# A change to a kernel

A Trainium2 kernel in raw Bass. Each change is traced through the code before it is run; then its result is given, and at the end why.

## The inputs

From the reference program:

~~~python
D_MODEL = 1024
BATCH = 1
SEQ = 2048
DEPTH = 1
N_META = 16
RWKV_HEADS = 16
RWKV_HEAD_DIM = 64
RWKV_WIDTH = RWKV_HEADS * RWKV_HEAD_DIM
LORA_W = 64
LORA_A = 64
SB_HEADS = 16
SB_HEAD_DIM = 64
SB_WIDTH = SB_HEADS * SB_HEAD_DIM
SB_BLOCK = 128
N_BRANCH = 2
RWKV_SHIFT_COLS = 3 * RWKV_WIDTH + LORA_W + LORA_A
IN_SIZES = (RWKV_SHIFT_COLS, RWKV_WIDTH, SB_WIDTH, SB_WIDTH, SB_WIDTH, SB_WIDTH, N_BRANCH * D_MODEL)
IN_COLS = RWKV_SHIFT_COLS + RWKV_WIDTH + 4 * SB_WIDTH + N_BRANCH * D_MODEL
RMS_EPS = 1e-6
GN_EPS = 64e-5
L2_EPS = 1e-12
DECAY_SCALE = 0.6065306597126334
kernel_name = "hybrid_rwkv7_stickbreaking_gated_layer"
_drawn_inputs = setup_inputs
def setup_inputs(seed: int = 0) -> dict:
    key = jax.random.key(seed)
    ks = jax.random.split(key, 18)
    f32 = jnp.float32
    def nrm(k, shape, s):
        return jax.random.normal(k, shape, f32) * s
    return {
        "x": nrm(ks[0], (BATCH, SEQ, D_MODEL), 1.0),
        "meta_tokens": nrm(ks[1], (N_META, D_MODEL), 1.0),
        "pre_norm_g": 1.0 + nrm(ks[2], (DEPTH, D_MODEL), 0.05),
        "post_norm_g": 1.0 + nrm(ks[3], (DEPTH, D_MODEL), 0.05),
        "w_in": nrm(ks[4], (DEPTH, D_MODEL, IN_COLS), D_MODEL ** -0.5),
        "rwkv_mu": jax.random.uniform(ks[5], (DEPTH, RWKV_SHIFT_COLS), f32),
        "rwkv_w0": nrm(ks[6], (DEPTH, RWKV_WIDTH), 0.5),
        "rwkv_w_up": nrm(ks[7], (DEPTH, LORA_W, RWKV_WIDTH), 0.5 * LORA_W ** -0.5),
        "rwkv_a0": nrm(ks[8], (DEPTH, RWKV_WIDTH), 0.5),
        "rwkv_a_up": nrm(ks[9], (DEPTH, LORA_A, RWKV_WIDTH), 0.5 * LORA_A ** -0.5),
        "rwkv_k_k": 0.85 + nrm(ks[10], (DEPTH, RWKV_WIDTH), 0.05),
        "rwkv_k_a": 1.0 + nrm(ks[11], (DEPTH, RWKV_WIDTH), 0.05),
        "rwkv_r_k": nrm(ks[12], (DEPTH, RWKV_HEADS, RWKV_HEAD_DIM), 0.1),
        "rwkv_gn_g": 1.0 + nrm(ks[13], (DEPTH, RWKV_WIDTH), 0.05),
        "rwkv_gn_b": nrm(ks[14], (DEPTH, RWKV_WIDTH), 0.02),
        "w_proj_rwkv": nrm(ks[15], (DEPTH, RWKV_WIDTH, D_MODEL), RWKV_WIDTH ** -0.5),
        "w_proj_sb": nrm(ks[16], (DEPTH, SB_WIDTH, D_MODEL), SB_WIDTH ** -0.5),
        "w_out": nrm(ks[17], (DEPTH, D_MODEL, D_MODEL), D_MODEL ** -0.5),
    }
def setup_inputs(seed=0):
    import zlib
    import numpy as np
    out = dict(_drawn_inputs(seed))
    spreads = {}
    factors = {'rwkv_k_k': 7.411, 'rwkv_gn_b': 4.931}
    for name, (base, spread) in spreads.items():
        noise = np.random.default_rng([zlib.crc32(name.encode()), seed]).standard_normal(out[name].shape)
        drawn = base * np.exp(spread * noise) if base else spread * noise
        out[name] = __import__('jax').numpy.asarray(drawn.astype(out[name].dtype))
    for name, factor in factors.items():
        out[name] = (out[name] * factor).astype(out[name].dtype)
    return out
~~~

## The kernel

This version passes the check below. Parts that the changes do not touch are left out, as marked.

~~~python
from collections import namedtuple
from contextlib import ExitStack
import concourse.bass as bass
from concourse import mybir
ALU = mybir.AluOpType
ACT = mybir.ActivationFunctionType
F32 = mybir.dt.float32
F32R = mybir.dt.float32r
P = 128
D = 1024
SEQ = 2048
META = 16
HEADS = 16
DH = 64
PAIRS = HEADS // 2
KC = D // P
CHUNK = 64
PAD = CHUNK - META
TOK = PAD + META + SEQ
NCH = TOK // CHUNK
# ... lines 21 to 55 left out
def norm_phase(nc, sem, t, io, half):
    with ExitStack() as ctx:
# ... lines 58 to 64 left out
        pt = [ctx.enter_context(nc.psum_tensor(f"pt{b}{half.name}", [P, KC, P], F32)) for b in range(2)]
        s_ = lambda name: sem(f"n{half.name}_{name}")
        zeroed = s_("zeroed")
# ... lines 68 to 90 left out
        def _(act):
            def norm(n, b, m):
# ... lines 93 to 97 left out
                act.activation(std[b][0:m, :], ssum[b][0:m, :], ACT.Sqrt, scale=1.0 / D,
                               bias=t["eps"][0:m, 0:1]).then_inc(rooted, 1)
# ... lines 100 to 104 left out
        def _(pe):
            def turn(n, b, m):
# ... lines 107 to 109 left out
                for k in range(KC):
                    mm = pe.transpose(pt[b][:, k, 0:m], hn[b][0:m, k * P:(k + 1) * P], t["identity"][0:m, 0:m])
# ... lines 112 to 114 left out
        def _(dve):
# ... lines 116 to 122 left out
            def split(n, b, m, at):
# ... lines 124 to 126 left out
                for part in range(2):
                    ks = slice(4 * part, 4 * part + 4)
# ... lines 129 to 145 left out
def project_phase(nc, sem, t, io, scratch, half):
# ... lines 147 to 163 left out
    with ExitStack() as ctx:
# ... lines 165 to 183 left out
        bank = [ctx.enter_context(nc.psum_tensor(f"pp{b}{half.name}", [P, 512], F32)) for b in range(RING)]
        low_bank, up_bank, sum_bank = [ctx.enter_context(nc.psum_tensor(f"pa{b}{half.name}", [P, 512], F32)) for b in range(3)]
# ... lines 186 to 196 left out
        pool_go, sp_go = s_("pool_go"), s_("sp_go")
# ... lines 198 to 227 left out
        def _(sp):
# ... lines 229 to 235 left out
            def store_staged(k, j, name, row0):
                for g, (at, size) in enumerate(RG):
# ... lines 238 to 241 left out
                    src = stage[store_of(i)][:, 0:size]
# ... lines 243 to 260 left out
            with sp.Fori(0, PAIRS) as k:
                for j in range(BLOCKS):
# ... lines 263 to 285 left out
                    if j == BGR:
                        for g, (at, size) in enumerate(SG):
# ... lines 288 to 297 left out
                            dst = scratch["kb"][c:c + n, :, bass.ds(k, 1), :].rearrange("n p o c -> p n (o c)")
# ... lines 299 to 347 left out
        def _(pe):
            def dense(out, b, at, size):
                for c in range(KC):
                    pe.matmul(out, w_hi[b][:, c, :], t["hn_hi"][:, c, at:at + size], start=c == 0, stop=False)
                    pe.matmul(out, w_hi[b][:, c, :], t["hn_lo"][:, c, at:at + size], start=False, stop=False)
                    mm = pe.matmul(out, w_lo[b][:, c, :], t["hn_hi"][:, c, at:at + size], start=False, stop=c == KC - 1)
# ... lines 354 to 378 left out
            def centred_values(k, g, at, size):
# ... lines 380 to 384 left out
                for i, (p, width) in enumerate(pieces_of_group(size)):
                    mm = pe.matmul(up_bank[0:width, P * i:P * i + P], mix[2][:, at + p:at + p + width], t["centre"][:, :],
                                   start=True, stop=True)
                mm.then_inc(vt_pe, 1)
            def turned_values(k, g):
# ... lines 390 to 395 left out
                for i, (p, width) in enumerate(pieces_of_group(size)):
                    mm = pe.transpose(sum_bank[0:width, P * i:P * i + P], dv[:, at + p:at + p + width], t["identity"][:, :])
# ... lines 398 to 438 left out
        def _(act):
# ... lines 440 to 482 left out
            def to_stage(k, j, g, size, func):
# ... lines 484 to 487 left out
                dst = stage[s][:, 0:size]
# ... lines 489 to 668 left out
        def _(pool):
            def final_keys(k, g, at, size):
# ... lines 671 to 673 left out
                pool.sem_inc(pool_go, 1)
                pool.tensor_scalar(gain[:, at:at + size], rate[:, at:at + size], col(K_A),
                                   col(OMKA), ALU.mult, ALU.add).then_inc(gain_done, 1)
                now(pool, gain_done, k, g)
                mixes(pool, k, BK, g)
                pool.tensor_tensor(gain[:, at:at + size], gain[:, at:at + size], mix[1][:, at:at + size],
                                   ALU.mult).then_inc(kfin_done, 1)
# ... lines 681 to 683 left out
                pool.tensor_tensor(kb[:, chunks(at, size), 0, :], by_chunk(gain, at, size), grow[:, chunks(at, size), :],
                                   ALU.mult).then_inc(k_done, 1)
            def scaled_units(k, g, at, size):
                now(pool, kk_done, k, g)
                pool.tensor_tensor(rate[:, at:at + size], rate[:, at:at + size], unit[:, at:at + size],
                                   ALU.mult).then_inc(kka_done, 1)
# ... lines 690 to 694 left out
            for s in (gain_done, kfin_done, k_done, kka_done, dv_done):
                pool.sem_inc(s, G)
# ... lines 697 to 705 left out
GROUPS = QT // GROUP
# ... lines 707 to 716 left out
def rank(g):
    turn = g % (2 * GROUPS)
    return min(turn, 2 * GROUPS - 1 - turn)
# ... lines 720 to 759 left out
def attention_phase(nc, sem, t, io, scratch):
    order = attention_schedule()
    LAG, ZB, TB, KB, WB = 3, 2, 4, 4, 8
# ... lines 763 to 765 left out
    with ExitStack() as ctx:
# ... lines 767 to 785 left out
        const_in = sem("a_const_in")
# ... lines 787 to 790 left out
        half_done, total_done, y_done = sem("a_half"), sem("a_total"), sem("a_y")
        gate_in = [sem(f"a_gate_in{b}") for b in range(2)]
        y_sent = [sem(f"a_y_sent{b}") for b in range(2)]
        block = ctx.enter_context(nc.Block())
        def reach(eng, s, count):
            if count > 0:
                eng.wait_ge(s, count)
# ... lines 798 to 806 left out
        def _(sp):
            def load(head, first, last, qk_sem, v_sem):
                u = head % 2
                rows = slice(DH * head, DH * head + DH)
                low, high = slice(0, DH), slice(DH, P)
                qs = slice(P * first, P * last)
                k0 = P * first + (META if first else 0)
                ks, src = slice(k0, P * last + META), slice(PAD + k0, PAD + P * last + META)
                sp.dma_start(q_parts[u][low, qs].bitcast(F32), scratch["q_hi"][rows, qs]).then_inc(qk_sem, 16)
                sp.dma_start(q_parts[u][high, qs].bitcast(F32), scratch["q_lo"][rows, qs]).then_inc(qk_sem, 16)
                for part in (low, high):
                    sp.dma_start(k_high[u][part, ks].bitcast(F32), scratch["k_hi"][rows, src]).then_inc(qk_sem, 16)
                    sp.dma_start(k_low[u][part, ks].bitcast(F32), scratch["k_lo"][rows, src]).then_inc(qk_sem, 16)
                tiles = slice(first, last)
# ... lines 821 to 827 left out
            def load_gate(g):
                row, at = D + DH * head_of(g), 512 * rank(g)
                sp.dma_start(gate[g % 2][:, :], scratch["gates"][row:row + DH, at:at + 512]).then_inc(gate_in[g % 2], 16)
            def store_y(g):
                row, at = D + DH * head_of(g), 512 * rank(g)
                sp.dma_start(scratch["y"][row:row + DH, at:at + 512], y[g % 2][:, :]).then_inc(y_sent[g % 2], 16)
            sp.dma_start(hidden[:, :], io["hidden"]).then_inc(const_in, 16)
            for p, (first, last) in enumerate(FIRST_PARTS):
                load(0, first, last, qk_first[p], v_first[p])
            load_gate(0)
            load_gate(1)
            for g in range(GROUPS_ALL):
                sp.wait_ge(y_done, g + 1)
                store_y(g)
                if g + 2 < GROUPS_ALL:
                    load_gate(g + 2)
# ... lines 844 to 849 left out
            for b in range(2):
                sp.wait_ge(y_sent[b], 16 * (GROUPS_ALL // 2))
        @block.tensor
        def _(pe):
# ... lines 854 to 876 left out
            def turn(g, kt, num):
# ... lines 878 to 881 left out
                for r in range(seen_by(g, kt), GROUP):
                    qt = GROUP * rank(g) + r
                    src = place(g, qt) + at
                    mm = pe.transpose(turned[num % TB][0:size, P * r:P * r + P], kept[g % 2][:, src:src + size],
                                      t["identity"][:, :])
                mm.then_inc(turn_done, 1)
# ... lines 888 to 899 left out
            def values(pair):
# ... lines 901 to 906 left out
                for step in range(2):
                    for mine in left:
                        if step < len(mine):
                            out, lhs, rhs, start, stop, final = mine[step]
                            mm = pe.matmul(out, lhs, rhs, start=start, stop=stop, skip_group_check=True)
                            if final:
                                mm.then_inc(value_done, 1)
# ... lines 914 to 921 left out
            for e in order:
                if e[0] == "logits":
                    logits(*e[1:])
                else:
                    turn(*e[1:])
# ... lines 927 to 930 left out
        def _(act):
            for e in finishing(order, last_values, LAG):
                if e[0] == "logits":
# ... lines 934 to 936 left out
                    act.activation(keep[num % KB][:, 0:size], z[num % ZB][:, 0:size], ACT.Sigmoid,
                                   scale=-DH ** -0.5).then_inc(keep_done, 1)
                elif e[0] == "values":
# ... lines 940 to 944 left out
                    act.copy(w[num % WB][0:size, c0:512], turned[num % TB][0:size, c0:512]).then_inc(copied, 1)
                else:
# ... lines 947 to 949 left out
                    act.copy(low_half[:, :], acc[g % 2][DH:P, :]).then_inc(half_done, 1)
        @block.vector
        def _(dve):
            dve.wait_ge(const_in, 16)
            for e in finishing(order, last_values, LAG):
                if e[0] == "logits":
# ... lines 956 to 965 left out
                    dst = kept[g % 2][:, end - size:end][:, ::-1]
                    if first:
                        dve.tensor_tensor_scan(dst, data, hidden[:, 512 - size:][:, ::-1], 1.0,
                                               ALU.mult, ALU.max).then_inc(scanned, 1)
                    else:
                        dve.tensor_tensor_scan(dst, data, data, kept[g % 2][:, end:end + 1],
                                               ALU.mult, ALU.bypass).then_inc(scanned, 1)
                elif e[0] == "sum":
                    g = e[1]
                    dve.wait_ge(half_done, g + 1)
                    reach(dve, y_done, g)
                    dve.tensor_tensor(total[:, :], acc[g % 2][0:DH, :], low_half[:, :], ALU.add).then_inc(total_done, 1)
                    dve.wait_ge(total_done, g + 1)
                    dve.wait_ge(gate_in[g % 2], 16 * (g // 2 + 1))
                    reach(dve, y_sent[g % 2], 16 * (g // 2))
                    dve.tensor_tensor(y[g % 2][:, :], total[:, :], gate[g % 2][:, :], ALU.mult).then_inc(y_done, 1)
LEVELS = [1, 2, 4, 8, 16, 32]
LAST = len(LEVELS) - 1
HP = PAIRS // 2
Programs = namedtuple("Programs", "sync tensor scalar vector gpsimd")
def rwkv_programs(nc, sem, t, io, scratch, tail):
    with ExitStack() as ctx:
        sb = lambda name, shape, dt=F32: ctx.enter_context(nc.sbuf_tensor(name, shape, dt))
        C = CHUNK
        grid = [P, PAIRS, C]
        tri, eye = sb("tri", [P, len(LEVELS), C]), sb("eye2", [P, C])
        full = [sb(f"full{h}", [P, P]) for h in range(2)]
# ... lines 993 to 996 left out
        scores = [[sb(f"scores{h}{b}", [P, PAIRS, P]) for b in range(3)] for h in range(2)]
        gg, bg = [sb(f"gg{b}", grid) for b in range(3)], [sb(f"bg{b}", grid) for b in range(3)]
        NT, off = sb("NT", grid), [sb(f"off{lv}", grid) for lv in range(len(LEVELS))]
        T2, X = sb("T2", [P, 2, 2, HP, C]), sb("X", [P, 2, HP, C])
        TT = [sb(f"TT{b}", grid) for b in range(3)]
        LV, R = sb("LV", grid), sb("R", grid)
        S, S_sum = [sb(f"S{b}", grid) for b in range(3)], sb("S_sum", grid)
        yc, y_out = [sb(f"yc{b}", grid) for b in range(3)], [sb(f"y_out{b}", grid) for b in range(3)]
        yc_sq, rstd = sb("yc_sq", grid), [sb(f"rstd{b}", grid) for b in range(3)]
        flip = ctx.enter_context(nc.psum_tensor("flip", [P, PAIRS, P], F32))
        even = ctx.enter_context(nc.psum_tensor("even", [P, PAIRS, P], F32))
# ... lines 1008 to 1014 stand in the diff
        ar_in, kb_in, v_in = [[sem(f"r_{x}_in{b}") for b in range(3)] for x in ("ar", "kb", "v")]
        gate_in, y_sent = [[sem(f"r_{x}{b}") for b in range(3)] for x in ("gate_in", "y_sent")]
        w_first_in, w_next_in = sem("r_w_first_in"), sem("r_w_next_in")
# ... lines 1018 to 1030 stand in the diff
        def x_bank(half):
            return even[:, HP * half:HP * half + HP, :].rearrange("p k c -> p (k c)")[:, 0:HP * C].rearrange(
                "p (k c) -> p k c", c=C)
        def p_bank(half):
            return odd[:, HP * half:HP * half + HP, :].rearrange("p k c -> p (k c)").rearrange(
                "p (a k c) -> p a k c", a=2, c=C)
        lv_bank = flip[:, HP:, :].rearrange("p k c -> p (k c)").rearrange("p (k c) -> p k c", c=C)
        var_bank = flip[:, 0:HP, :].rearrange("p k c -> p (k c)").rearrange("p (k c) -> p k c", c=C)
        def sync(sp):
            sp.dma_start(tri[:, :, :], io["tri"].rearrange("p (k c) -> p k c", c=C)).then_inc(s["const_in"], 16)
            sp.dma_start(full[0][:, :], io["full_even"]).then_inc(s["const_in"], 16)
            sp.dma_start(full[1][:, :], io["full_odd"]).then_inc(s["const_in"], 16)
            sp.dma_start(eye[:, :], io["eye2"]).then_inc(s["const_in"], 16)
            def load_keys(n, b):
                sp.dma_start(KB[b][:, :, :, :], scratch["kb"][bass.ds(n, 1)].rearrange("o p k c -> p (o k) c").rearrange(
                    "p k (a c) -> p k a c", a=2)).then_inc(kb_in[b], 16)
            def load_queries(n, b):
                sp.dma_start(AR[b][:, :, :, :], scratch["ar"][bass.ds(n, 1)].rearrange("o p k c -> p (o k) c").rearrange(
                    "p k (a c) -> p k a c", a=2)).then_inc(ar_in[b], 16)
            def load_values(n, b):
                v = scratch["v_tok"][bass.ds(C * n, C), :].rearrange("p (k h c) -> p k h c", h=2, c=DH)
                sp.dma_start(VU[b][DH:P, :, 0, :], v[:, :, 0, :]).then_inc(v_in[b], 16)
                sp.dma_start(VU[b][0:DH, :, 1, :], v[:, :, 1, :]).then_inc(v_in[b], 16)
            def load_gate(tile, name, m, b):
                sp.dma_start(tile[b][:, :, :], scratch[name][bass.ds(m - 1, 1)].rearrange(
                    "o p k c -> p (o k) c")).then_inc(gate_in[b], 16)
# ... lines 1057 to 1089 stand in the diff
                    sp.wait_ge(first_low, n - 1)
                    sp.dma_start(tail["w_raw"][n % 2][:, :], weight_rows(io, n)).then_inc(w_first_in if n == 2 else w_next_in, 16)
            for b in range(3):
                sp.sem_inc(y_sent[b], 16)
            load_keys(0, 0)
            load_queries(0, 0)
            load_values(0, 0)
            for c in range(AHEAD):
                if c < 2:
                    sp.dma_start(tail["w_raw"][c][:, :], weight_rows(io, c)).then_inc(w_first_in, 16)
                sp.dma_start(tail["y_raw"][c][:, :], y_tile(scratch, c)).then_inc(y_first_in, 16)
            walk(sp, body)
        def tensor(pe):
            def body(n, b, turn):
                b1, b2 = (b + 2) % 3, (b + 1) % 3
# ... lines 1105 to 1152 stand in the diff
                            mm = pe.matmul(chain[hs, k, :], TT[b1][hs, k, :], R[hs, k, :], start=True, stop=True)
                    mm.then_inc(s["u_pe"], 1)
# ... lines 1155 to 1178 stand in the diff
                def first_product(half):
# ... lines 1180 to 1186 stand in the diff
                            mm = pe.matmul(x_bank(half)[hs, k, :], off[0][hs, HP * half + k, :], eye[hs, :], start=True, stop=True)
                    mm.then_inc(s["x_pe"], 1)
                def product(lv, half):
                    reach(pe, "off_done", (LAST + 1) * n + lv + 1)
                    if lv == 1:
                        reach(pe, "x_out", 12 * n + half + 1)
# ... lines 1193 to 1199 stand in the diff
                            mm = pe.matmul(x_bank(half)[hs, k, :], off[lv][hs, HP * half + k, :], T2[hs, half, 0, k, :],
                                           start=True, stop=True)
                    mm.then_inc(s["x_pe"], 1)
                def advance(lv, half):
                    reach(pe, "x_out", 12 * n + 2 * lv + half + 1)
# ... lines 1205 to 1237 stand in the diff
        def scalar(act):
            def body(n, b, turn):
                b1, b2 = (b + 2) % 3, (b + 1) % 3
                if inside(n, 0):
                    reach(act, "kbt_pe", n + 1)
                    for half in range(2):
                        ks = slice(HP * half, HP * half + HP)
                        act.copy(KBt[b][:, ks, :, :].rearrange("p k h c -> p k (h c)"), flip[:, ks, :]).then_inc(s["kbt_out"], 1)
                    reach(act, "st_pe", n + 1)
# ... lines 1247 to 1278 stand in the diff
                    act.wait_ge(y_first_in, 16 * AHEAD)
                    act.copy(tail["y_hi"][n - 1][:, :], tail["y_raw"][n - 1][:, :]).then_inc(y_first_high, 1)
            walk(act, body)
# ... lines 1282 to 1296 stand in the diff
                    for half in range(2):
                        reach(dve, "x_pe", 12 * n + half + 1)
                        dve.tensor_tensor(T2[:, half, 0, :, :], x_bank(half), eye[:, :].unsqueeze(1).broadcast_to([P, HP, C]),
                                          ALU.add).then_inc(s["x_out"], 1)
                for lv in range(1, LAST + 1):
                    if inside(n, 0):
                        for half in range(2):
# ... lines 1304 to 1309 stand in the diff
                        reach(dve, "s_sum", n)
# ... lines 1311 to 1321 stand in the diff
                                      tail["first_hi"][:, n - 1, :].bitcast(F32), ALU.subtract).then_inc(first_low, 1)
                    dve.wait_ge(y_first_high, n)
                    dve.tensor_tensor(tail["y_lo"][n - 1][:, :], tail["y_raw"][n - 1][:, :],
                                      tail["y_hi"][n - 1][:, :].bitcast(F32), ALU.subtract).then_inc(y_first_low, 1)
            dve.memset(S[0][:, :, :], 0.0).then_inc(s["zeroed"], 1)
            dve.sem_inc(s["s_done"], 1)
            dve.wait_ge(s["const_in"], 64)
            walk(dve, body)
        def gpsimd(pool):
            def tt(out, a, b, op, name):
                pool.tensor_tensor(out, a, b, op).then_inc(s[name], 1)
            def body(n, b, turn):
                if inside(n, 0):
                    reach(pool, "nt_out", 2 * n + 2)
                    for lv in range(len(LEVELS)):
                        reach(pool, "x_pe", 12 * (n - 1) + 2 * lv + 2)
                        tt(off[lv][:, :, :], NT[:, :, :], tri[:, lv, :].unsqueeze(1).broadcast_to(grid), ALU.mult, "off_done")
                        if lv == 0:
                            reach(pool, "t_pe", 10 * n)
                            reach(pool, "off_done", (LAST + 1) * n + 1)
# ... lines 1342 to 1363 stand in the diff
            banks_free(eng)
            for name, count in (("off_done", len(LEVELS) * NCH), ("tt_init", NCH), ("var_pe", NCH - 1), ("s_done", NCH),
                                ("rstd_done", 2 * NCH - 2), ("y_done", NCH - 1)):
                reach(eng, name, count)
            for b in range(3):
                eng.wait_ge(y_sent[b], 16 + 16 * sum(1 for m in range(1, NCH) if m % 3 == b))
        def operands_ready(eng):
            eng.wait_ge(first_low, AHEAD)
            eng.wait_ge(y_first_low, AHEAD)
        def raw_weights_ready(eng):
# ... lines 1374 to 1379 left out
Y_SLOTS, M_SLOTS, G_SLOTS = 3, 4, KC
# ... lines 1381 to 1384 left out
def weight_rows(io, wi):
    part, k = divmod(wi, KC)
    src, row = ((io["w_proj"], D), (io["w_proj"], 0), (io["w_out"], 0))[part]
    return src[row + P * k:row + P * k + P, :]
# ... lines 1389 to 1407 left out
def tail_programs(nc, sem, t, io, out, scratch, tail, w_rest, mixed, chunks):
# ... lines 1409 to 1413 left out
    with ExitStack() as ctx:
# ... lines 1415 to 1421 left out
        bank = [ctx.enter_context(nc.psum_tensor(f"bb{b}", [P, GT], F32)) for b in range(KC)]
        w_in = [sem(f"b_w_in{b}") for b in range(2)]
        y_in = [sem(f"b_y_in{b}") for b in range(Y_SLOTS)]
        gate_in = [sem(f"b_gate_in{b}") for b in range(G_SLOTS)]
# ... lines 1426 to 1458 left out
        def split_mixed_high(act, n):
# ... lines 1460 to 1462 left out
            act.copy(m_hi[n % 2][:, :, :], m_raw[n % 2][:, :, :]).then_inc(m_high, 1)
# ... lines 1464 to 1477 left out
        def branch_sync(sp):
# ... lines 1479 to 1484 left out
            def load_gate(stage, m):
                row = (D if stage < S_STAGES else 0) + P * m
                at = GT * (stage % S_STAGES)
                if stage:
                    sp.wait_ge(sent[m], 16 * stage)
                sp.dma_start(gate[m][:, :], scratch["merge"][row:row + P, at:at + GT]).then_inc(gate_in[m], 16)
# ... lines 1491 to 1499 left out
            for i in range(STEPS):
# ... lines 1501 to 1509 left out
                if k in (6, 7):
                    for m in range(M_SLOTS * (k - 6), M_SLOTS * (k - 6) + M_SLOTS):
                        load_gate(stage, m)
# ... lines 1513 to 1519 left out
        def branch_scalar(act):
            def store(stage, m):
                at = GT * (stage % S_STAGES)
                if stage < S_STAGES:
                    act.wait_ge(gated, KC * stage + m + 1)
                else:
                    act.wait_ge(added, KC * (stage - S_STAGES) + m + 1)
                act.dma_start(scratch["mixed"][P * m:P * m + P, at:at + GT], gate[m][:, :]).then_inc(sent[m], 16)
            for i in range(STEPS):
                stage, k = divmod(i, KC)
                wi = split_at(i)
                if wi is not None:
# ... lines 1532 to 1538 left out
                    act.copy(parts(wi)[0], w_raw[wi % 2][:, :]).then_inc(w_high, 1)
                if i >= AHEAD:
# ... lines 1541 to 1546 left out
                    act.copy(y_hi[b][:, :], y_raw[b][:, :]).then_inc(y_high, 1)
                if k == 2 and 1 <= stage <= S_STAGES:
                    for m in range(KC):
                        store(stage - 1, m)
                if k in (3, 4) and stage > S_STAGES:
                    for m in range(M_SLOTS * (k - 3), M_SLOTS * (k - 3) + M_SLOTS):
                        store(stage - 1, m)
            for n in range(2):
                split_mixed_high(act, n)
            for m in range(KC):
                store(STAGES - 1, m)
        def branch_tensor(pe):
            banks_free(pe)
            operands_ready(pe)
            for i in range(STEPS):
# ... lines 1562 to 1569 left out
                for m in range(KC):
                    if k == 0 and stage:
                        pe.wait_ge(gated, KC * (stage - 1) + m + 1)
                    cols = slice(P * m, P * m + P)
                    pe.matmul(bank[m][:, :], hi[:, cols], y_hi[b][:, :], start=k == 0, stop=False)
                    pe.matmul(bank[m][:, :], hi[:, cols], y_lo[b][:, :], start=False, stop=False)
                    mm = pe.matmul(bank[m][:, :], lo[:, cols], y_hi[b][:, :], start=False, stop=k == KC - 1)
                    if k == KC - 1:
                        mm.then_inc(product, 1)
                    elif m == KC - 1:
                        mm.then_inc(chunk_used, 1)
        def branch_vector(dve):
            def mix(stage):
                for m in range(KC):
                    dve.wait_ge(product, KC * stage + m + 1)
                    dve.wait_ge(gate_in[m], 16 * (stage + 1))
                    dve.tensor_tensor(gate[m][:, :], bank[m][:, :], gate[m][:, :], ALU.mult).then_inc(gated, 1)
# ... lines 1587 to 1602 left out
        def branch_gpsimd(pool):
            for n in range(KC * S_STAGES):
# ... lines 1605 to 1607 left out
                pool.tensor_tensor(gate[m][:, :], gate[m][:, :], other[n % M_SLOTS][:, :], ALU.add).then_inc(added, 1)
    with ExitStack() as ctx:
# ... lines 1610 to 1618 left out
        acc = [ctx.enter_context(nc.psum_tensor(f"oo{b}", [P, D], F32)) for b in range(2)]
# ... lines 1620 to 1627 left out
        def output_sync(sp):
# ... lines 1629 to 1633 left out
            sp.dma_start(post_g[:, :], io["post_norm_g"].broadcast_to([P, D])).then_inc(g_in, 16)
# ... lines 1635 to 1640 left out
        def output_scalar(act):
            def norm(n):
                u = n % 2
                act.wait_ge(product_o, n + 1)
                act.activation(squares[:, :], acc[u][:, :], ACT.Square, accum_out=ssum[u][:, :]).then_inc(summed, 1)
                act.wait_ge(summed, n + 1)
                act.activation(std[u][:, :], ssum[u][:, :], ACT.Sqrt, scale=1.0 / D, bias=t["eps"][:, 0:1]).then_inc(rooted, 1)
            def store(n):
                act.wait_ge(added_o, n + 1)
                act.dma_start(out[P * n:P * n + P, :], result[n % 2][:, :]).then_inc(sent_o[n % 2], 16)
            for n in range(TILES):
# ... lines 1652 to 1654 left out
                if n:
                    store(n - 1)
            store(TILES - 1)
            for u in range(2):
                act.wait_ge(sent_o[u], 16 * (TILES // 2))
        def output_tensor(pe):
            for n in range(TILES):
# ... lines 1662 to 1665 left out
                for half in range(2):
                    if n < 2:
                        banks_mixed(pe, 2 * n + half)
                    cols = slice(512 * half, 512 * half + 512)
                    for k in range(KC):
                        dst = acc[u][:, cols]
                        hi, lo = weights(k, cols)
                        pe.matmul(dst, m_hi[u][:, k, :], hi, start=k == 0, stop=False)
                        pe.matmul(dst, m_hi[u][:, k, :], lo, start=False, stop=False)
                        mm = pe.matmul(dst, m_lo[u][:, k, :], hi, start=False, stop=k == KC - 1)
                mm.then_inc(product_o, 1)
        def output_vector(dve):
            def norm(n):
                u = n % 2
                dve.wait_ge(rooted, n + 1)
                dve.reciprocal(rinv[u][:, :], std[u][:, :]).then_inc(inverted, 1)
# ... lines 1682 to 1684 left out
                dve.scalar_tensor_tensor(normed[u][:, :], acc[u][:, :], rinv[u][:, 0:1], post_g[:, :], ALU.mult,
                                         ALU.mult).then_inc(scaled, 1)
# ... lines 1687 to 1774 left out
def kernel(x, meta_tokens, pre_norm_g, post_norm_g, w_in, rwkv_mu, rwkv_w0, rwkv_w_up, rwkv_a0, rwkv_a_up,
# ... lines 1776 to 1798 left out
    before, upto = j < i, j <= i
# ... lines 1800 to 1819 left out
    for name, a in {**given, **constants}.items():
        arrays["in_" + name] = np.ascontiguousarray(a)
        io[name] = nc.dram_tensor("in_" + name, a.shape, mybir.dt.from_np(a.dtype), kind="ExternalInput").ap()
# ... lines 1823 to 1826 left out
~~~

## The check

Each version is built for the chip and then run in the instruction-level simulator with its race detector on. The run must end, and the outputs must be finite and agree with the reference within bounds. A version can fail by a data race, a semaphore race, a deadlock, NaN or inf, wrong values, a read of memory that it has not written, or a refusal by the build. The simulator fills memory that was never written with NaN and refuses most reads of bytes that still belong to an earlier tile.

## Change 1, to the kernel above

~~~diff
--- before.py
+++ after.py
@@ -1008,7 +1008,7 @@
         odd = ctx.enter_context(nc.psum_tensor("odd", [P, PAIRS, P], F32))
         chain = ctx.enter_context(nc.psum_tensor("chain", grid, F32))
         y_bank = ctx.enter_context(nc.psum_tensor("y_bank", grid, F32))
-        names = """pe_go sp_go const_in zeroed kbt_pe kbt_out st_pe nt_out st_out off_done tt_init x_pe x_out t_pe t_out
+        names = """const_in zeroed kbt_pe kbt_out st_pe nt_out st_out off_done tt_init x_pe x_out t_pe t_out tt_out
             r_pe r_out u_pe u_even u_odd s_pe s_sum s_done lv_pe lv_out y_pe yc_out sq_out var_pe std_done rstd_done
             y_n1 y_n2 y_done"""
         s = {name: sem("r_" + name) for name in names.split()}
@@ -1018,13 +1018,11 @@
         y_first_in, y_next_in = sem("r_y_first_in"), sem("r_y_next_in")
         first_high, first_low, y_first_high, y_first_low = [sem("r_" + x) for x in (
             "first_high", "first_low", "y_first_high", "y_first_low")]
-        def go(pe):
-            pe.sem_inc(s["pe_go"], 1)
         def reach(eng, name, count):
             if count > 0:
                 eng.wait_ge(s[name], count)
         def walk(eng, body):
-            for n in range(NCH + 3):
+            for n in range(NCH + 4):
                 body(n, n % 3, n // 3)
         def inside(n, back, first=0):
             return first <= n - back < NCH
@@ -1057,33 +1055,31 @@
             def paced(n, lv):
                 if inside(n, 0):
                     reach(sp, "x_pe", 12 * n + 2 * lv + 1)
-                    sp.sem_inc(s["sp_go"], 1)
             def store(m, b):
                 reach(sp, "y_done", m)
-                sp.sem_inc(s["sp_go"], 1)
                 sp.dma_start(scratch["y"][0:D, bass.ds(C * m - C, C)].rearrange("(k p) c -> p k c", p=P),
                              y_out[b][:, :, :]).then_inc(y_sent[b], 16)
             def body(n, b, turn):
                 nb, gb = (b + 1) % 3, (b + 2) % 3
                 if inside(n, -1):
+                    reach(sp, "st_pe", n - 1)
+                    load_keys(n + 1, nb)
+                if inside(n, 2, 1):
+                    reach(sp, "y_done", n - 5)
+                    paced(n, 1)
+                    load_gate(gg, "gg", n - 2, nb)
+                    paced(n, 2)
+                    load_gate(bg, "bg", n - 2, nb)
+                if inside(n, -1):
                     reach(sp, "y_pe", n - 2)
                     if n == 2:
                         reach(sp, "s_pe", n - 1)
-                    sp.sem_inc(s["sp_go"], 1)
-                    load_keys(n + 1, nb)
-                    paced(n, 1)
+                    paced(n, 4)
                     load_queries(n + 1, nb)
-                    paced(n, 2)
+                    paced(n, 5)
                     load_values(n + 1, nb)
-                if inside(n, 1, 1):
-                    reach(sp, "y_done", n - 4)
-                    sp.sem_inc(s["sp_go"], 1)
-                    paced(n, 3)
-                    load_gate(gg, "gg", n - 1, gb)
-                    paced(n, 4)
-                    load_gate(bg, "bg", n - 1, gb)
-                if inside(n, 3, 1):
-                    store(n - 3, b)
+                if inside(n, 4, 1):
+                    store(n - 4, gb)
                 if 2 <= n < 2 + AHEAD:
                     sp.wait_ge(y_first_low, n - 1)
                     sp.dma_start(tail["y_raw"][n - 2][:, :], y_tile(scratch, n - 2 + Y_SLOTS)).then_inc(y_next_in, 16)
@@ -1105,48 +1101,49 @@
                 if inside(n, 0):
                     pe.wait_ge(kb_in[b], 16 * turn + 16)
                     reach(pe, "lv_out", n)
-                    reach(pe, "std_done", n - 3)
-                    go(pe)
+                    reach(pe, "std_done", n - 4)
                     for k in range(PAIRS):
                         mm = pe.transpose(flip[:, k, :], KB[b][:, k, :, :].rearrange("p a c -> p (a c)"), t["identity"][:, :])
                     mm.then_inc(s["kbt_pe"], 1)
                     pe.wait_ge(ar_in[b], 16 * turn + 16)
                     reach(pe, "x_out", 12 * n)
                     reach(pe, "t_out", 10 * n)
-                    go(pe)
+                    reach(pe, "tt_out", 8 * n)
                     for k in range(PAIRS):
                         for h, dst in ((0, even), (1, odd)):
                             hs = slice(DH * h, DH * h + DH)
                             mm = pe.matmul(dst[:, k, :], KB[b][hs, k, :, :].rearrange("p a c -> p (a c)"),
                                            AR[b][hs, k, :, :].rearrange("p a c -> p (a c)"), start=True, stop=True)
                     mm.then_inc(s["st_pe"], 1)
-                if inside(n, 2, 1):
+                def state_part():
                     reach(pe, "yc_out", n - 3)
-                    reach(pe, "u_even", n - 1)
-                    reach(pe, "u_odd", n - 1)
-                    go(pe)
                     for k in range(PAIRS):
                         for h in range(2):
                             hs = slice(DH * h, DH * h + DH)
                             pe.matmul(y_bank[hs, k, :], S[b2][hs, k, :], AR[b2][hs, k, 1, :], start=k == 0, stop=False,
                                       skip_group_check=True)
-                    for k in range(PAIRS):
+                def value_part(quarter):
+                    reach(pe, "u_even", n - 1)
+                    reach(pe, "u_odd", n - 1)
+                    for k in range(2 * quarter, 2 * quarter + 2):
                         for h in range(2):
                             hs = slice(DH * h, DH * h + DH)
                             mm = pe.matmul(y_bank[hs, k, :], VU[b2][:, k, h, :], scores[h][b2][:, k, C:], start=False,
                                            stop=k == PAIRS - 1, skip_group_check=True)
-                    mm.then_inc(s["y_pe"], 1)
+                    if quarter == 3:
+                        mm.then_inc(s["y_pe"], 1)
                 if inside(n, 1):
                     reach(pe, "s_done", n)
-                    go(pe)
                     for k in range(PAIRS):
                         for h in range(2):
                             hs = slice(DH * h, DH * h + DH)
                             mm = pe.matmul(chain[hs, k, :], AR[b1][hs, k, 0, :], S[b1][hs, k, :], start=True, stop=True)
                     mm.then_inc(s["r_pe"], 1)
+                if inside(n, 2, 1):
+                    state_part()
+                if inside(n, 1):
                     reach(pe, "r_out", n)
                     reach(pe, "t_out", 10 * n)
-                    go(pe)
                     for k in range(PAIRS):
                         for h in range(2):
                             hs = slice(DH * h, DH * h + DH)
@@ -1155,24 +1152,23 @@
                 def next_state():
                     reach(pe, "u_even", n)
                     reach(pe, "u_odd", n)
-                    go(pe)
                     for k in range(PAIRS):
                         for h in range(2):
                             hs = slice(DH * h, DH * h + DH)
                             mm = pe.matmul(chain[hs, k, :], KBt[b1][:, k, h, :], VU[b1][:, k, h, :], start=True, stop=True)
                     mm.then_inc(s["s_pe"], 1)
-                def own_values():
+                def own_values(quarter):
                     pe.wait_ge(v_in[b], 32 * turn + 32)
                     reach(pe, "kbt_out", 2 * n + 2)
                     reach(pe, "st_out", 2 * n + 2)
-                    go(pe)
-                    for k in range(PAIRS):
+                    for k in range(2 * quarter, 2 * quarter + 2):
                         for h in range(2):
                             us, hs = slice(DH * (1 - h), DH * (1 - h) + DH), slice(DH * h, DH * h + DH)
                             mm = pe.matmul(lv_bank[hs, k, :], scores[h][b][us, k, 0:C], VU[b][us, k, h, :], start=True, stop=True)
-                    mm.then_inc(s["lv_pe"], 1)
+                    if quarter == 3:
+                        mm.then_inc(s["lv_pe"], 1)
                 def variance():
-                    reach(pe, "sq_out", n - 2)
+                    reach(pe, "sq_out", n - 3)
                     if inside(n, 0):
                         reach(pe, "kbt_out", 2 * n + 1)
                     pe.matmul(var_bank[:, :, :], t["ones_sum"][:, :], yc_sq[:, :, :], start=True, stop=True).then_inc(s["var_pe"], 1)
@@ -1180,7 +1176,6 @@
                     reach(pe, "off_done", (LAST + 1) * n + 1)
                     reach(pe, "nt_out", 2 * n + 2)
                     reach(pe, "st_out", 2 * n + 1)
-                    go(pe)
                     for k in range(HP):
                         for h in range(2):
                             hs = slice(DH * h, DH * h + DH)
@@ -1193,7 +1188,6 @@
                         reach(pe, "tt_init", n + 1)
                     else:
                         reach(pe, "t_out", 10 * n + 2 * (lv - 2) + half + 1)
-                    go(pe)
                     for k in range(HP):
                         for h in range(2):
                             hs = slice(DH * h, DH * h + DH)
@@ -1205,33 +1199,37 @@
                     if lv == 1:
                         reach(pe, "st_out", 2 * n + 2)
                         reach(pe, "tt_init", n + 1)
-                    go(pe)
-                    if lv < LAST:
-                        for k in range(HP):
-                            for h in range(2):
-                                hs = slice(DH * h, DH * h + DH)
-                                pe.matmul(p_bank(half)[hs, 0, k, :], T2[hs, half, 1, k, :], X[hs, half, k, :], start=True, stop=True)
+                    else:
+                        reach(pe, "tt_out", 8 * n + 2 * (lv - 2) + half + 1)
                     for k in range(HP):
                         for h in range(2):
                             hs = slice(DH * h, DH * h + DH)
-                            mm = pe.matmul(p_bank(half)[hs, 1, k, :], X[hs, half, k, :], T2[hs, half, 1, k, :], start=True, stop=True)
+                            if lv < LAST:
+                                mm = pe.matmul(p_bank(half)[hs, 0, k, :], T2[hs, half, 1, k, :], X[hs, half, k, :], start=True, stop=True)
+                            else:
+                                mm = pe.matmul(p_bank(half)[hs, 1, k, :], X[hs, half, k, :], T2[hs, half, 1, k, :], start=True, stop=True)
                     mm.then_inc(s["t_pe"], 1)
+                def between(lv, step):
+                    if lv <= 2 and inside(n, 0):
+                        own_values(2 * (lv - 1) + step)
+                    if 3 <= lv <= 4 and inside(n, 2, 1):
+                        value_part(2 * (lv - 3) + step)
                 if inside(n, 0):
                     first_product(0)
                     first_product(1)
                 if inside(n, 1) and n < NCH:
                     next_state()
+                if inside(n, 3, 1):
+                    variance()
                 for lv in range(1, LAST + 1):
                     if inside(n, 0):
                         product(lv, 0)
                         product(lv, 1)
+                    between(lv, 0)
+                    if inside(n, 0):
                         advance(lv, 0)
-                    if lv == 2 and inside(n, 0):
-                        own_values()
-                    if lv == 3 and inside(n, 2, 1):
-                        variance()
-                    if inside(n, 0):
                         advance(lv, 1)
+                    between(lv, 1)
             pe.wait_ge(s["const_in"], 64)
             pe.wait_ge(s["zeroed"], 1)
             walk(pe, body)
@@ -1247,32 +1245,29 @@
                     reach(act, "off_done", (LAST + 1) * n)
                     act.copy(NT[0:DH, :, :], even[0:DH, :, 0:C]).then_inc(s["nt_out"], 1)
                     act.copy(NT[DH:P, :, :], odd[DH:P, :, 0:C]).then_inc(s["nt_out"], 1)
-                if inside(n, 2, 1):
-                    reach(act, "y_pe", n - 2)
-                    reach(act, "var_pe", n - 3)
-                    reach(act, "y_done", n - 5)
-                    act.activation(yc_sq[:, :, :], y_bank[:, :, :], ACT.Square).then_inc(s["sq_out"], 1)
-                    act.copy(yc[b2][:, :, :], y_bank[:, :, :]).then_inc(s["yc_out"], 1)
                 if inside(n, 1):
                     reach(act, "u_pe", n)
                     act.copy(VU[b1][0:DH, :, 0, :], chain[0:DH, :, :]).then_inc(s["u_even"], 1)
                 for lv in range(1, LAST + 1):
+                    if inside(n, 0):
+                        for half in range(2):
+                            reach(act, "t_pe", 10 * n + 2 * (lv - 1) + half + 1)
+                            dst = T2[:, half, 0, :, :] if lv < LAST else TT[b][:, HP * half:HP * half + HP, :]
+                            act.copy(dst, p_bank(half)[:, lv // LAST, :, :]).then_inc(s["t_out"], 1)
+                    if lv == 1 and inside(n, 3, 1):
+                        reach(act, "var_pe", n - 3)
+                        act.activation(rstd[b][:, :, :], var_bank[:, :, :], ACT.Sqrt, scale=1.0 / DH,
+                                       bias=t["eps"][:, 1:2]).then_inc(s["std_done"], 1)
+                    if lv == 2 and inside(n, 0):
+                        reach(act, "lv_pe", n + 1)
+                        reach(act, "r_out", n)
+                        act.copy(LV[:, :, :], lv_bank).then_inc(s["lv_out"], 1)
                     if lv == 4 and inside(n, 2, 1):
-                        reach(act, "var_pe", n - 2)
-                        act.activation(rstd[b2][:, :, :], var_bank[:, :, :], ACT.Sqrt, scale=1.0 / DH,
-                                       bias=t["eps"][:, 1:2]).then_inc(s["std_done"], 1)
-                    if not inside(n, 0):
-                        continue
-                    for half in range(2):
-                        reach(act, "t_pe", 10 * n + 2 * (lv - 1) + half + 1)
-                        if lv < LAST:
-                            act.copy(T2[:, half, :, :, :], p_bank(half)).then_inc(s["t_out"], 1)
-                        else:
-                            act.copy(TT[b][:, HP * half:HP * half + HP, :], p_bank(half)[:, 1, :, :]).then_inc(s["t_out"], 1)
-                        if lv == 3 and half == 0:
-                            reach(act, "lv_pe", n + 1)
-                            reach(act, "r_out", n)
-                            act.copy(LV[:, :, :], lv_bank).then_inc(s["lv_out"], 1)
+                        reach(act, "y_pe", n - 2)
+                        reach(act, "var_pe", n - 3)
+                        reach(act, "y_done", n - 5)
+                        act.activation(yc_sq[:, :, :], y_bank[:, :, :], ACT.Square).then_inc(s["sq_out"], 1)
+                        act.copy(yc[b2][:, :, :], y_bank[:, :, :]).then_inc(s["yc_out"], 1)
                 if 1 <= n <= AHEAD:
                     act.wait_ge(w_first_in, 16 * max(n, 2))
                     act.copy(tail["first_hi"][:, n - 1, :], tail["w_raw"][(n - 1) % 2][:, :]).then_inc(first_high, 1)
@@ -1282,15 +1277,19 @@
         def vector(dve):
             def body(n, b, turn):
                 b1, b2 = (b + 2) % 3, (b + 1) % 3
+                def masked(h, src):
+                    reach(dve, "nt_out", 2 * n + h + 1)
+                    dve.tensor_tensor(scores[h][b][:, :, :], src[:, :, :],
+                                      full[h][:, :].unsqueeze(1).broadcast_to([P, PAIRS, P]), ALU.mult).then_inc(s["st_out"], 1)
                 if inside(n, 0):
-                    for h, src in ((0, even), (1, odd)):
-                        reach(dve, "nt_out", 2 * n + h + 1)
-                        dve.tensor_tensor(scores[h][b][:, :, :], src[:, :, :],
-                                          full[h][:, :].unsqueeze(1).broadcast_to([P, PAIRS, P]), ALU.mult).then_inc(s["st_out"], 1)
+                    masked(0, even)
                 if inside(n, 1):
                     reach(dve, "r_pe", n)
                     reach(dve, "lv_out", n)
                     dve.tensor_tensor(R[:, :, :], chain[:, :, :], LV[:, :, :], ALU.add).then_inc(s["r_out"], 1)
+                if inside(n, 0):
+                    masked(1, odd)
+                if inside(n, 1):
                     reach(dve, "u_pe", n)
                     dve.tensor_copy(VU[b1][DH:P, :, 1, :], chain[DH:P, :, :]).then_inc(s["u_odd"], 1)
                 if inside(n, 0):
@@ -1304,6 +1303,10 @@
                             reach(dve, "x_pe", 12 * n + 2 * lv + half + 1)
                             dve.tensor_tensor(X[:, half, :, :], x_bank(half), eye[:, :].unsqueeze(1).broadcast_to([P, HP, C]),
                                               ALU.add).then_inc(s["x_out"], 1)
+                        for half in range(2 if lv < LAST else 0):
+                            reach(dve, "t_pe", 10 * n + 2 * (lv - 1) + half + 1)
+                            dve.transpose(T2[:, half, 1, :, :].rearrange("p k c -> p (k c)"),
+                                          p_bank(half)[:, 0, :, :].rearrange("p k c -> p (k c)")).then_inc(s["tt_out"], 1)
                     if lv == 1 and inside(n, 1) and n < NCH:
                         reach(dve, "s_pe", n)
                         dve.tensor_tensor(S_sum[:, :, :], chain[:, :, :], S[b1][:, :, :], ALU.add).then_inc(s["s_sum"], 1)
@@ -1311,11 +1314,11 @@
                         reach(dve, "y_pe", n - 3)
                         dve.tensor_tensor(S[b][:, :, :], S_sum[:, :, :], t["w_end"][:, bass.ds(n - 1, 1), :].rearrange(
                             "p o k -> p (o k)").unsqueeze(2).broadcast_to(grid), ALU.mult).then_inc(s["s_done"], 1)
-                if inside(n, 2, 1):
-                    reach(dve, "std_done", n - 2)
+                if inside(n, 3, 1):
+                    reach(dve, "std_done", n - 3)
                     for part in range(2):
                         ks = slice(HP * part, HP * part + HP)
-                        dve.reciprocal(rstd[b2][:, ks, :], rstd[b2][:, ks, :]).then_inc(s["rstd_done"], 1)
+                        dve.reciprocal(rstd[b][:, ks, :], rstd[b][:, ks, :]).then_inc(s["rstd_done"], 1)
                 if 1 <= n <= AHEAD:
                     dve.wait_ge(first_high, n)
                     dve.tensor_tensor(tail["first_lo"][:, n - 1, :], tail["w_raw"][(n - 1) % 2][:, :],
@@ -1342,22 +1345,22 @@
                             pool.tensor_tensor(T2[:, :, 1, :, :], off[0][:, :, :].rearrange("p (a k) c -> p a k c", a=2),
                                                eye[:, :].unsqueeze(1).unsqueeze(1).broadcast_to([P, 2, HP, C]),
                                                ALU.add).then_inc(s["tt_init"], 1)
-                if inside(n, 3, 1):
-                    m = n - 3
+                if inside(n, 4, 1):
+                    m, c = n - 4, (n - 4) % 3
                     reach(pool, "rstd_done", 2 * m)
                     reach(pool, "yc_out", m)
-                    pool.wait_ge(gate_in[b], 32 * (turn - 1) + 32 * (1 if b else 0))
-                    pool.wait_ge(y_sent[b], 16 * (turn - 1) + 16 * (1 if b else 0))
-                    tt(y_out[b][:, :, :], yc[b][:, :, :], rstd[b][:, :, :], ALU.mult, "y_n1")
+                    pool.wait_ge(gate_in[c], 32 * (m // 3 + (1 if c else 0)))
+                    pool.wait_ge(y_sent[c], 16 * (m // 3 + (1 if c else 0)))
+                    tt(y_out[c][:, :, :], yc[c][:, :, :], rstd[c][:, :, :], ALU.mult, "y_n1")
                     reach(pool, "y_n1", m)
-                    tt(y_out[b][:, :, :], y_out[b][:, :, :], gg[b][:, :, :], ALU.mult, "y_n2")
+                    tt(y_out[c][:, :, :], y_out[c][:, :, :], gg[c][:, :, :], ALU.mult, "y_n2")
                     reach(pool, "y_n2", m)
-                    tt(y_out[b][:, :, :], y_out[b][:, :, :], bg[b][:, :, :], ALU.add, "y_done")
+                    tt(y_out[c][:, :, :], y_out[c][:, :, :], bg[c][:, :, :], ALU.add, "y_done")
             pool.wait_ge(s["const_in"], 64)
             walk(pool, body)
         def banks_free(eng):
             for name, count in (("kbt_out", 2 * NCH), ("st_out", 2 * NCH), ("nt_out", 2 * NCH), ("x_out", 12 * NCH),
-                                ("t_out", 10 * NCH), ("lv_out", NCH), ("r_out", NCH), ("u_even", NCH), ("u_odd", NCH),
+                                ("tt_out", 8 * NCH), ("t_out", 10 * NCH), ("lv_out", NCH), ("r_out", NCH), ("u_even", NCH), ("u_odd", NCH),
                                 ("s_sum", NCH - 1), ("yc_out", NCH - 1), ("sq_out", NCH - 1), ("std_done", NCH - 1)):
                 reach(eng, name, count)
         def settled(eng):
~~~

### Trace

1. Hunks in order.
- Names: `pe_go` and `sp_go` go, `tt_out` is new, `go` is deleted, `walk` runs `NCH + 4` = 37 trips.
- Sync: keys wait on `st_pe`; gates load for chunk n-2 into slot `nb`; queries and values are paced at levels 4 and 5; the store is of chunk n-4 from slot `gb`.
- PE head: `std_done` n-4; new wait `tt_out` 8n; the `y_bank` group is split into `state_part` and four `value_part` quarters.
- `own_values` comes in quarters; `variance` waits `sq_out` n-3.
- `advance` writes only `p_bank[0]` for lv<5 and only `p_bank[1]` for lv=5, and waits on `tt_out`.
- Scalar: copies one half of `p_bank`; Sqrt at lv 1, `LV` at lv 2, Square and `yc` at lv 4.
- Vector: `masked` is split around `R`; new `dve.transpose` from `p_bank(half)[:, 0]` into `T2[:, half, 1]`; reciprocal on `rstd[b]`.
- Pool: m = n-4, slot m%3. `banks_free` gains `tt_out`.

2. Counts of `tt_out`. Levels 1 to 4 with two halves give 8 per chunk. `advance(lv, half)` waits `8n + 2(lv-2) + half + 1`: n=0, lv=2, half 0 waits 1, the first transpose; lv=5, half 1 waits 8. The final `8 * NCH` = 264 matches. Only VectorE increments it.

3. The new transpose and its neighbours in PSUM. `odd` is [128, 8, 128] fp32, 4 KiB per partition, two banks. `p_bank(half)` is `odd[:, 4*half:4*half+4, :]`, 512 fp32, one whole bank; `[:, 0]` is its first 256 columns on all 128 partitions. Two readers follow `advance(1, 0)` at n=0:
- ScalarE: `reach(act, "t_pe", 10*n + 2*(lv-1) + half + 1)` = 1, then `act.copy(dst, p_bank(half)[:, lv // LAST, :, :])`.
- VectorE: `reach(dve, "t_pe", ...)` = 1, then `dve.transpose(..., p_bank(half)[:, 0, :, :]...)`.

Does anything order the two? Before the transpose VectorE waits on `nt_out` 1 and 2, `x_pe` 1 to 4 and `t_pe` 1; `nt_out` counts ScalarE copies that come before the `T2` copy. Before its copy ScalarE waits on `kbt_pe`, `st_pe` and `t_pe` 1. PE issued `advance(1, 0)` after `x_out` 3, `st_out` 2 and `tt_init` 1, all earlier than the transpose. In the chunk loop no `t_out` wait stands on VectorE and no `tt_out` wait on ScalarE. The Trainium skill, page "PSUM — Partial Sum Buffer", states that two engines on one bank and quadrant at once raise a collision error, a ScalarE read against a VectorE read included, and that colliding reads mostly return wrong data. Both engines are released by the same increment and read the same columns in all four quadrants. This is an unordered bank conflict, in chunk 0, level 1, repeated eight times per chunk.

4. Values of the transpose. The old code formed both products by matmul: `p[0] = T2_1.T @ X` and `p[1] = X.T @ T2_1`, a full 64×64 transpose of each other. The Trainium skill, page "VectorE: DVE Perf Modes", states that the VectorE transpose turns 32×32 blocks only, each in place. That equals the full transpose when the off-diagonal 32×32 blocks are zero. `T2[..1]` starts as `off[0] + eye`; levels 1 to 4 use `LEVELS` 2, 4, 8, 16, so the products stay inside diagonal blocks of at most 32, provided `tri` masks as the level sizes suggest. The construction of `tri` is left out. Level 32 still goes by matmul into `p[1]`, and `lv // LAST` = 1 selects it. Shapes are [128, 256] fp32, both divisible by 32, PSUM to SBUF. No value fault is shown.

5. `T2[..1]` hazards. The transpose overwrites what `advance(lv, half)` read; its `t_pe` wait covers that. PE rewrites `p_bank` at lv+1 after `tt_out`, and after `product(lv+1, half)` waited `t_out`. Pool's `tt_init` write at n waits `t_pe` 10n, and the last `advance` calls waited `tt_out` 8n-1 and 8n. The score matmuls into `odd` wait `t_out` 10n and `tt_out` 8n. These pairs are ordered.

6. `chain` against `y_bank`: [128, 8, 64] fp32 is one bank each. `state_part` waits `yc_out` n-3, which follows the Square on ScalarE's FIFO. `start=k == 0` clears quadrants per h; the intervening matmuls write `chain`, `even`, `odd` and `flip`, never `y_bank`, so the open group keeps its bits until `value_part(3)` at lv 4. At n=33 and 34 `between` still runs `value_part`, giving `y_pe` 32.

7. `flip`. `variance` at n writes bank 0 after `kbt_out` 2n+1. The Sqrt of trip n-1 raises `std_done` to n-4, which the transposes of trip n wait for. For n=33 to 35 no transpose runs: `variance` at n waits `sq_out` n-3, raised at lv 4 of trip n-1, after that trip's Sqrt at lv 1 on the same queue. `yc_sq` is rewritten after `var_pe` n-3. `lv_bank` quarters wait `kbt_out` 2n+2; transposes wait `lv_out` n. All closed.

8. Key loads. `load_keys(n+1)` overwrites `KB` of chunk n-2; `st_pe` n-1 is that chunk's score group, after its transposes. At n=2: slot 0, wait 1. PE at n+1 needs `kb_in`, issued at the start of sync trip n. Sync trip n later waits `y_pe` n-2 and `x_pe` 12n+9 and 12n+11, all produced in PE trip n, which needs only loads of trip n-1, so no cycle forms.

9. Value loads. `VU[nb]` held chunk n-2, read by `value_part` (`y_pe` n-2), `next_state` in trip n-1 and `own_values` earlier; `x_pe` 12n+11 comes later in PE order than all of them. `AR` likewise, with `state_part` before `y_pe`.

10. Gates and stores. Chunk m=n-2 uses slot (n+1)%3 = m%3. n=3: m=1, slot 1, pool waits `gate_in[1]` 32 and `y_sent[1]` 16 (the preset). m=3: slot 0, 32 and 16. m=4: 64 and 32. The load waits `y_done` n-5 = m-3. The store of n-4 uses (n+2)%3 = (n-4)%3; the last is m=32 at n=36. `y_done` n-4 comes from pool trip n, needing `rstd_done` from VectorE trip n-1 and gates from sync trip n-2.

11. `rstd[b]` at trip n holds chunk n-3 and overwrites chunk n-6, read by pool in trip n-2 (`y_done` n-6). ScalarE waited `y_done` n-6 in trip n-1 at lv 4. `yc[b2]` waits `y_done` n-5. Both are covered.

12. Removed `go` increments carried no wait. Each wait is now followed directly by a matmul, DMA or another wait, and no line waited on `pe_go` or `sp_go` of this function.

13. Weighing. Counts, slots and values hold as far as printed; the value argument depends on the unprinted `tri`. The one fault is step 3: ScalarE's copy and VectorE's transpose read the same bank of `odd` after one `t_pe` count, unordered on every schedule, first in chunk 0 at level 1. The residual doubt is whether the detector flags read against read. The forecast is a PSUM bank conflict.

Verdict before the run: it fails with a data race (chance of passing: 17 in 100).

### Result

The version failed with a data race.

~~~text
PsumBankConflict: PSUM bank conflict (core 0): Activation READ(odd) and the earlier DVE READ(odd) both use PSUM bank 4, partitions 0-31, and nothing orders them: the earlier instruction is DVE instruction #2012 and engine Activation is only synchronized with DVE instructions through #2010.
Prior Instruction I-36353 : DVE StreamTranspose wait:S[r_t_pe]>=1 out=[dt.float32@T2_set+256:[[1024, 128], [1, 256]]] in=[dt.float32@odd_set:[[1024, 128], [1, 256]]]  update:S[r_tt_out]++1
Current Instruction I-34505 : ACT TensorCopy wait:S[r_t_pe]>=1 out=[dt.float32@T2_set:[[1024, 128], [1, 256]]] in=[dt.float32@odd_set:[[1024, 128], [1, 256]]]  update:S[r_t_out]++1
~~~

## Trying a fix

Step 3 of the trace found it. The message's `StreamTranspose`, DVE #2012, and the `TensorCopy` on Activation both read `odd` in PSUM bank 4 after the same `r_t_pe` count 1, while Activation is synchronized with DVE only through #2010. ScalarE's copy must wait for this transpose's `tt_out` count.

~~~diff
--- before.py
+++ after.py
@@ -1253,4 +1253,6 @@
                         for half in range(2):
                             reach(act, "t_pe", 10 * n + 2 * (lv - 1) + half + 1)
+                            if lv < LAST:
+                                reach(act, "tt_out", 8 * n + 2 * (lv - 1) + half + 1)
                             dst = T2[:, half, 0, :, :] if lv < LAST else TT[b][:, HP * half:HP * half + HP, :]
                             act.copy(dst, p_bank(half)[:, lv // LAST, :, :]).then_inc(s["t_out"], 1)
~~~

At levels 1 to 4 each ScalarE copy now follows the transpose of its own half; `8 * n + 2 * (lv - 1) + half + 1` is that transpose's count, and level 5 has none. The transpose waits for `t_pe` and for `x_pe`, whose products need only earlier `t_out`, so no cycle appears. The next write of the bank still waits for both readers. The remaining risk is a fault the first one hid, such as wrong values through the unprinted `tri`. Chance of passing: 84 in 100.

The patched version passed the check.

The pass confirms that one wait on `tt_out` at levels 1 to 4 orders the pair, makes no cycle in the simulator, and leaves the values within bounds; the patched version was not run on a chip. The patch cures the fault and keeps every line of the change. It gives up the overlap of the two reads of one half's bank, and fixes their order as transpose first, so that each copy also follows the VectorE work ahead of that transpose. The mirror wait, on VectorE for the copy's `t_out` count before the transpose, would order the same pair.

## Why change 1 failed

The rule that decides the case comes from the Trainium skill, page "PSUM — Partial Sum Buffer": two engines may not touch one bank and quadrant at once, a ScalarE read against a VectorE read included. Before the change, ScalarE alone read the products that `advance` writes to `p_bank`, so no order between readers of those products was needed.

A chip can be harmed as well, whenever the two reads overlap in time: the same page reports a collision error and mostly wrong data for such reads.

The trace in hindsight. Step 3 decided it and holds. The result settles the doubt of step 13: the detector does flag read against read. Step 4 rested on the left-out construction of `tri`; the patched version keeps the same 32×32 transpose of the same values and passed, so that argument is borne out in the simulator for these inputs. The patched version leaves the waits of steps 6 to 12 unchanged, and its run reported no race, deadlock or wrong value from them.

To carry over. When a change adds a second engine that reads a matmul result in PSUM, check whether the two can touch the same bank and quadrant. If they can, the two reads need an order between them, whichever semaphore counts release them; a shared count, as here, does not order them.
